# A change to a kernel

A Trainium2 kernel in Tile. Each change is traced through the code before it is run; then its result is given, and at the end why.

## The inputs

From the reference program:

~~~python
D_MODEL = 1024
BATCH = 1
SEQ = 1024
DEPTH = 2
DEC_BATCH = 8
DEC_SEQ = 8
PAST_LEN = 8192
PAGE_SIZE = 128
N_MIXERS = 2
N_A = (DEPTH + 1) // 2
N_B = DEPTH // 2
CONV_A = 3
CONV_B = 31
D_FF = ((8 * D_MODEL // 3 + 255) // 256) * 256
PLE_DIM = 256
RMS_EPS = 1e-6
LN_EPS = 1e-5
kernel_name = "hybrid_shortconv_conformer_decoder_step"
_first_inputs = setup_inputs
_narrow_inputs = setup_inputs
_drawn_inputs = setup_inputs
def setup_inputs(seed: int = 0) -> dict:
    key = jax.random.key(seed)
    ks = iter(jax.random.split(key, 40))
    f32 = jnp.float32
    D = D_MODEL
    def nrm(shape, scale):
        return jax.random.normal(next(ks), shape, f32) * scale
    def gain(shape):
        return 1.0 + nrm(shape, 0.01)
    return {
        "x_prompt": nrm((BATCH, SEQ, D), 1.0),
        "x_sample": nrm((DEC_BATCH, DEC_SEQ, D), 1.0),
        "p_prompt": nrm((DEPTH, BATCH, SEQ, PLE_DIM), 1.0),
        "p_sample": nrm((DEPTH, DEC_BATCH, DEC_SEQ, PLE_DIM), 1.0),
        "state_conv_a": nrm((N_A, DEC_BATCH, CONV_A - 1, D), 1.0),
        "state_conv_b": nrm((N_B, DEC_BATCH, CONV_B - 1, D), 0.5),
        "g_mix": gain((DEPTH, D)),
        "g_ffn": gain((DEPTH, D)),
        "g_ple": gain((DEPTH, D)),
        "g_final": gain((D,)),
        "a_w_in": nrm((N_A, D, 3 * D), D ** -0.5),
        "a_conv": nrm((N_A, CONV_A, D), CONV_A ** -0.5),
        "a_w_out": nrm((N_A, D, D), D ** -0.5),
        "b_w_pw1": nrm((N_B, D, 2 * D), D ** -0.5),
        "b_b_pw1": nrm((N_B, 2 * D), 0.01),
        "b_conv": nrm((N_B, CONV_B, D), CONV_B ** -0.5),
        "b_b_conv": nrm((N_B, D), 0.01),
        "b_ln_g": gain((N_B, D)),
        "b_ln_b": nrm((N_B, D), 0.01),
        "b_w_pw2": nrm((N_B, D, D), D ** -0.5),
        "b_b_pw2": nrm((N_B, D), 0.01),
        "ffn_w_gu": nrm((DEPTH, D, 2 * D_FF), D ** -0.5),
        "ffn_w_down": nrm((DEPTH, D_FF, D), D_FF ** -0.5),
        "ple_w_gate": nrm((DEPTH, D, D), D ** -0.5),
        "ple_w_proj": nrm((DEPTH, PLE_DIM, D), PLE_DIM ** -0.5),
    }
def setup_inputs(seed=0):
    import zlib
    import numpy as np
    out = dict(_first_inputs(seed))
    spreads = {}
    factors = {}
    for name, (base, spread) in spreads.items():
        noise = np.random.default_rng([zlib.crc32(name.encode()), seed]).standard_normal(out[name].shape)
        drawn = base * np.exp(spread * noise) if base else spread * noise
        out[name] = __import__('jax').numpy.asarray(drawn.astype(out[name].dtype))
    for name, factor in factors.items():
        out[name] = (out[name] * factor).astype(out[name].dtype)
    return out
def setup_inputs(seed=0):
    out = dict(_narrow_inputs(seed))
    wider = {'g_mix': 3.67,
     'g_ffn': 8.83,
     'g_ple': 12.0,
     'g_final': 6.4,
     'b_b_pw1': 5.84,
     'b_b_conv': 8.81,
     'b_ln_g': 12.0,
     'b_ln_b': 12.0,
     'b_b_pw2': 11.21}
    for name, times in wider.items():
        mean = out[name].mean()
        out[name] = (mean + times * (out[name] - mean)).astype(out[name].dtype)
    return out
def setup_inputs(seed=0):
    import zlib
    import numpy as np
    out = dict(_drawn_inputs(seed))
    spreads = {}
    factors = {'g_ple': 2.738}
    for name, (base, spread) in spreads.items():
        noise = np.random.default_rng([zlib.crc32(name.encode()), seed]).standard_normal(out[name].shape)
        drawn = base * np.exp(spread * noise) if base else spread * noise
        out[name] = __import__('jax').numpy.asarray(drawn.astype(out[name].dtype))
    for name, factor in factors.items():
        out[name] = (out[name] * factor).astype(out[name].dtype)
    return out
~~~

## The kernel

This version passes the check below. Parts that the changes do not touch are left out, as marked.

~~~python
from collections import deque
from contextlib import ExitStack
import math
import numpy as np
import concourse.bacc as bacc
import concourse.bass as bass
import concourse.tile as tile
from concourse import mybir
from concourse._compat import with_exitstack
from concourse.bass_utils import run_bass_kernel_spmd
F32 = mybir.dt.float32
F32R = mybir.dt.float32r
# ... lines 13 to 15 left out
P = 128
D = 1024
KD = D // P
DFF = 2816
KF = DFF // P
PLE = 256
KP = PLE // P
SEQ = 1024
NS = 8
LS = 8
T = SEQ + NS * LS
CA = 3
CB = 31
HALF = 512
TB = T - HALF
RMS_EPS = 1e-6
LN_EPS = 1e-5
POOL_TAPS = 7
HALF_TILE = 8.0
_V = {}
_nv = 0
for _name, _n in (
    ("g_mix", 2 * KD), ("g_ffn", 2 * KD), ("g_ple", 2 * KD), ("g_final", KD),
    ("a_conv", CA * KD), ("b_b_pw1", 2 * KD), ("b_conv", CB * KD), ("b_b_conv", KD),
    ("b_ln_g", KD), ("b_ln_b", KD), ("b_b_pw2", KD),
):
    _V[_name] = _nv
    _nv += _n
NV = _nv
LA = CA - 1
LB = CB - 1
UA0_COLS = LA + SEQ + NS * (LA + LS)
SMP_A = LA + SEQ
UA_COLS = LB + HALF
UB_COLS = LB + HALF + NS * (LB + LS)
SMP_B = LB + HALF
# ... lines 52 to 58 stand in the diff
WH = KH * P
N_MIX = 4 * KD
N_UNITS_0 = N_MIX + 3 * KF
N_PLE = KD + KP
N_PW1 = 2 * KD
N_UNITS_1 = KD + 3 * KF + KD
N_UNITS = N_UNITS_0 + N_PLE + N_PW1 + KP + N_UNITS_1
class Group:
    def __init__(self, off, n, chunks, base, width):
        self.off, self.n, self.chunks, self.base, self.width = off, n, chunks, base, width
GJ = Group(0, T, [(0, 288), (288, 512), (800, 288)], 224, 1536)
GA = Group(0, HALF, [(0, HALF)], 0, 512)
GB = Group(HALF, TB, [(0, TB // 2), (TB // 2, TB // 2)], HALF - TB // 2, 1024)
GS = Group(0, T, [(0, TH // 2), (TH // 2, TH // 2)], HALF - TH // 2, 1024)
GB1 = Group(HALF, 320, [(0, 320)], 0, 512)
GB2 = Group(HALF + 320, TB - 320, [(0, TB - 320)], 0, 512)
def hidden_order(split):
    starts = np.cumsum([0] + split).tolist()
    ops = [("up", i) for i in range(split[0])]
    for b, n in enumerate(split):
        nxt = range(starts[b + 1], starts[b + 2]) if b + 1 < len(split) else range(0)
        if len(nxt):
            ops.append(("up", nxt[0]))
        ops.append(("down", b, starts[b], n))
        ops += [("up", i) for i in nxt[1:]]
# ... lines 84 to 91 left out
class Paced:
    def __init__(self, engine, fixed, column):
        self.engine, self.fixed, self.column, self.at = engine, fixed, column, 0.0
    def __getattr__(self, name):
        f = getattr(self.engine, name)
        def call(out, *args, **kw):
            if name != "dma_start":
                self.at += self.fixed + self.column * math.prod(out.shape[1:])
            return f(out, *args, **kw)
        return call
    def wait(self, other):
        self.at = max(self.at, other.at)
# ... lines 104 to 108 left out
        self.gpsimd = Paced(nc.gpsimd, 0.05, 0.0022)
        self.sync = nc.sync
class Net:
    RAW, RING = 2, 3
    FIRST = slice(0, 2 * P), slice(2 * P, KD * P)
    def __init__(self, ctx, tc, xT, wall, pT, sa, sb, vecs, yT, sa_p, sa_s, sb_p, sb_s):
        self.ctx, self.tc, self.nc = ctx, tc, Engines(tc.nc)
        self.xT, self.wall, self.pT, self.sa, self.sb, self.vecs = xT, wall, pT, sa, sb, vecs
        self.yT, self.sa_p, self.sa_s, self.sb_p, self.sb_s = yT, sa_p, sa_s, sb_p, sb_s
        first = list(range(N_UNITS_0))
        middle = list(range(N_UNITS_0, N_UNITS_0 + N_PLE + N_PW1))
        proj = list(range(middle[-1] + 1, N_UNITS - N_UNITS_1))
        rest = list(range(N_UNITS - N_UNITS_1, N_UNITS))
        pw1 = middle[-N_PW1:]
        self.order = first + middle + middle[:-N_PW1] + proj[:1] + pw1 + proj[1:] + 2 * rest + rest[-KD:]
        self.raw, self.hi, self.lo = {}, {}, {}
        self.n_raw = self.n_prep = self.blk = 0
# ... lines 126 to 132 stand in the diff
        self.bg = deque()
        self.spare = []
        self.slots = deque(["w"] * self.RING)
        self.shift_late = True
        self.sums_split = True
        self.lanes = [deque(), deque()]
        self.lane_cost = [0.0, HALF_TILE]
        self.pe_later = []
    def wtile(self, name, slot, dtype=F32):
        return self.pw.tile([P, KD * P], dtype, name=name, tag=f"w{slot}", bufs=1)
    def wpair(self):
        i = self.RAW + self.n_conv % self.RING
        self.n_conv += 1
        return self.wtile("whi", i, F32R), self.wtile("wlo", i + self.RING, F32R)
    def fetch_to(self, n):
        while self.n_raw < min(n, self.limit):
            i = self.n_raw % (self.RAW + len(self.spare))
            if i < self.RAW:
                t = self.wtile("wraw", i)
            else:
                t = self.ppl.tile([P, 2, TB], F32, name="wraw2", tag=self.spare[i - self.RAW])
                t = t.rearrange("p a b -> p (a b)")[:, :KD * P]
            self.nc.sync.dma_start(t, self.wall[self.order[self.n_raw]])
            self.raw[self.n_raw] = t
            self.n_raw += 1
    def fetch_first(self, piece):
        for u in range(2):
# ... lines 160 to 162 left out
            self.nc.sync.dma_start(self.raw[u][:, c], self.wall[self.order[u]][:, c])
        self.n_raw = 2
    def prep_first(self, piece):
        nc = self.nc
        for u in range(2):
            if piece == 0:
                self.hi[u], self.lo[u] = self.wpair()
            c = self.FIRST[piece]
            nc.scalar.activation(self.hi[u][:, c], self.raw[u][:, c], AF.Copy)
            (nc.gpsimd if piece else nc.vector).tensor_tensor(
                self.lo[u][:, c], self.raw[u][:, c], self.hi[u][:, c].bitcast(F32), ALU.subtract)
        self.n_prep = 2
    def prep_to(self, n):
        nc = self.nc
        while self.n_prep < min(n, self.limit):
            u = self.n_prep
            self.fetch_to(u + 1)
            raw = self.raw.pop(u)
            kind = self.slots[0]
            self.slots.rotate(-1)
            if kind == "w":
                hi, lo = self.wpair()
            else:
                hi, lo = (
                    self.pX.tile([P, 2, TB], F32R, name=n, tag="C")
                    .rearrange("p a b -> p (a b)")[:, :KD * P] for n in ("whi2", "wlo2"))
            nc.scalar.wait(nc.tensor)
            nc.scalar.activation(hi, raw, AF.Copy)
            if self.order[u] in self.staged:
                nc.sync.dma_start(lo.bitcast(F32), self.staged[self.order[u]])
            else:
                nc.gpsimd.wait(nc.scalar)
                nc.gpsimd.tensor_tensor(lo, raw, hi.bitcast(F32), ALU.subtract)
            self.hi[u], self.lo[u] = hi, lo
            self.n_prep += 1
            self.fetch_to(u + 1 + self.RAW + len(self.spare))
            self.hi.pop(u - len(self.slots), None)
            self.lo.pop(u - len(self.slots), None)
    def stage(self, flush=False):
        nc = self.nc
        if self.stage_slots is None or not flush and nc.tensor.at < self.stage_at:
            return
        self.stage_at = max(self.stage_at + self.STAGE_EVERY, nc.tensor.at - self.STAGE_EVERY / 2)
# ... lines 206 to 208 left out
        if done is not None:
            (u, i), lo = done
            if u not in self.staged:
                self.staged[u] = self.pd.tile([P, KD * P], F32, name=f"dlo{u}")
            nc.scalar.dma_start(self.staged[u][:, i * WH:(i + 1) * WH], lo)
        fetch = self.to_stage and not self.stage_ends
        if self.stage_raw and (len(self.stage_raw) == len(raws) - 2 or not fetch):
            u, raw = self.stage_raw.popleft()
# ... lines 217 to 222 left out
        if fetch:
            u, i = self.to_stage.popleft()
# ... lines 225 to 227 left out
            self.stage_raw.append(((u, i), raw))
    def stage_with(self, his=None, raws=None):
# ... lines 230 to 232 left out
        self.stage_slots, self.stage_at = his and (deque(his), deque(raws)), self.nc.tensor.at
        self.stage_ends = False
    def stage_tiles(self, pool, a, b):
        return [lambda name, dtype, i=i: pool.tile([P, WH], dtype, name=name, tag=f"s{i}", bufs=1) for i in range(a, b)]
    ORDER = "A11", "S2", "S3", "S1", "S4", "A12", "A22"
    ORDER_0 = "A11", "A12", "S2", "S3", "S1", "S4", "A22"
    def pair_fetch(self, i):
        raw = [self.wtile("wraw", k) for k in range(2)]
        self.pairs[i] = {
            n: t[:, c * WH:(c + 1) * WH] for t, n, c in zip(
                (raw[0], raw[0], raw[1], raw[1]), ("A11", "A12", "A21", "A22"), (0, 1, 0, 1))}
        for k, t in enumerate(raw):
            self.nc.sync.dma_start(t, self.wall[N_MIX + 2 * i + k])
    def pair_sums(self, i):
        nc = self.nc
        p = self.pairs[i]
        s = self.pws.tile([P, 4, WH], F32, name="ws", tag="s", bufs=1)
        for k in range(4):
            p[f"S{k + 1}"] = s[:, k]
        for d, a, b, op in ("S1", "A21", "A22", ALU.add), ("S2", "S1", "A11", ALU.subtract), (
                "S4", "A12", "S2", ALU.subtract), ("S3", "A11", "A21", ALU.subtract):
            nc.vector.tensor_tensor(p[d], p[a], p[b], op)
    def pair_cell(self, i, name):
        nc = self.nc
        pool, tag = self.ring[0]
        self.ring.rotate(-1)
        w = pool.tile([P, 2, WH], F32R, name="w7", tag=tag, bufs=1)
        src = self.pairs[i][name]
        nc.scalar.activation(w[:, 0], src, AF.Copy)
        (nc.gpsimd if name[0] == "A" else nc.vector).tensor_tensor(
            w[:, 1], src, w[:, 0].bitcast(F32), ALU.subtract)
        self.cell[i, name] = w
    def product(self, ps, w, xs, ks=range(KD // 2)):
        for k in ks:
            x = xs[k]
            for i, (h, part) in enumerate(((0, 0), (0, 1), (1, 0))):
# ... lines 269 to 274 left out
    def block(self, g, ps, blk, x, first, last):
        u, s = divmod(blk, KD)
        whi = self.hi[u][:, s * P:(s + 1) * P]
        wlo = self.lo[u][:, s * P:(s + 1) * P]
        for i, (w, part) in enumerate(((whi, 0), (whi, 1), (wlo, 0))):
# ... lines 280 to 286 left out
        return self.pps.tile([P, max(g.width, self.PSW)], F32, name="ps", tag="ps")
    def item(self, g, rhs, mid=()):
        ps = self.psum(g)
        for k, x in enumerate(rhs):
            self.prep_to(self.blk // KD + len(self.slots))
            self.block(g, ps, self.blk, x, k == 0, k == len(rhs) - 1)
            self.blk += 1
            self.stage()
            for at, f in mid:
                if at == k:
# ... lines 297 to 299 left out
    def pair(self, g, rhs):
        ps = [self.psum(g) for _ in range(2)]
        self.prep_to(self.blk // KD + len(self.slots))
        for k, x in enumerate(rhs):
            for i in range(2):
                self.block(g, ps[i], self.blk + i * len(rhs) + k, x, k == 0, k == len(rhs) - 1)
        self.blk += 2 * len(rhs)
# ... lines 307 to 313 left out
    def next_bg(self):
        if self.bg:
            return self.bg.popleft()
        live = [i for i in range(2) if self.lanes[i]]
# ... lines 318 to 324 left out
        step = self.lanes[i].popleft()
        self.lane_cost[i] += step[0]
        return step
    def after(self, ahead=None):
        self.later()
        nc = self.nc
        while ahead is not None and max(
                nc.vector.at - ahead, nc.gpsimd.at - ahead - self.POOL_AHEAD) < nc.tensor.at:
# ... lines 333 to 336 left out
    def drain(self):
        while True:
# ... lines 339 to 341 left out
            elif self.pe_later:
# ... lines 343 to 356 left out
    def tmp(self, g, name="t"):
        return self.pt.tile([P, self.TW], F32, name=name, tag="t")[:, :g.n]
    def hs(self, g, j):
        return self.h[j][:, g.off:g.off + g.n]
    def norm_split(self, g, j, gain, by_pool=False):
# ... lines 362 to 365 left out
        if by_pool:
            t = self.tmp(g, "hg")
# ... lines 368 to 373 left out
    def norm_stat(self, g, j, eng=None, sq=None):
        nc = self.nc
        eng = eng or nc.gpsimd
        acc = self.sqacc[:, g.off:g.off + g.n]
        if j == 0:
            nc.scalar.activation(acc, self.hs(g, j), AF.Square)
        else:
            sq = self.tmp(g, "sq") if sq is None else sq
            nc.scalar.activation(sq, self.hs(g, j), AF.Square)
            eng.tensor_tensor(acc, acc, sq, ALU.add)
    def halves(self, g, src):
        if not self.sums_split:
            return [src]
        hi, lo = (
            self.pt.tile([P, self.TW], F32R, name=n, tag="t")[:, :g.n] for n in ("sh", "sl"))
        self.nc.scalar.activation(hi, src, AF.Copy)
        self.nc.vector.tensor_tensor(lo, src, hi.bitcast(F32), ALU.subtract)
        return hi, lo
    def ones_mm(self, ps, parts, c):
        for i, x in enumerate(parts):
            w = self.ones if len(parts) == 1 else self.ones_r
            self.nc.tensor.matmul(ps, w, x[:, c], start=(i == 0), stop=(i == len(parts) - 1))
    def rsqrt(self, v, out, g):
        nc = self.nc
        e = self.tmp(g, "nt")
# ... lines 399 to 401 left out
        nc.vector.scalar_tensor_tensor(out, e, 1.5, out, ALU.add, ALU.mult)
    def sum_p(self, g, parts, use):
        for i, (c, n) in enumerate(g.chunks):
            if not self.PSW:
                ps = self.pps.tile([P, 512], F32, name="st", tag=f"m{i % 2}", bufs=1)[:, :n]
            else:
                ps = self.pps.tile([P, self.PSW], F32, name="ps", tag="ps")[:, :n]
            self.ones_mm(ps, parts, slice(c, c + n))
            use(ps, slice(c, c + n))
    def rms(self, g, begin, end):
        nc = self.nc
        def one():
            self.parts = self.halves(g, self.sqacc[:, g.off:g.off + g.n])
        def two():
            v = self.sqacc if g is GJ else self.tmp(g, "nv")
            self.sum_p(g, self.parts, lambda ps, c: nc.vector.tensor_scalar(
                v[:, c], ps, 1.0 / D, RMS_EPS, ALU.mult, ALU.add))
# ... lines 419 to 422 left out
    def add_h(self, g, j, ps, bias=None):
        h = self.hs(g, j)
        if bias is None:
            self.nc.vector.tensor_tensor(h, ps, h, ALU.add)
        else:
            self.nc.vector.scalar_tensor_tensor(h, ps, bias, h, ALU.add, ALU.add)
    def mixer_a(self, y):
        nc = self.nc
        g = GJ
        r = self.rg(g)
        self.r2 = self.pu0.tile([P, T], F32, name="r2", bufs=1)
        acts = {}
        def up(f):
# ... lines 436 to 439 left out
            t = self.tmp(g)
# ... lines 441 to 448 left out
            if f == 0:
                psb = self.item(g, y, self.rms(g, 1, 4))
                b = self.tmp(g)
# ... lines 452 to 459 left out
            q = self.tmp(g)
            for k in reversed(range(CA)):
                for o, i in ((q[:, :SEQ], u[:, k:k + SEQ]), (smp(q[:, SEQ:]), usm[:, :, k:k + LS])):
                    if k == CA - 1:
                        nc.scalar.activation(o, i, AF.Copy, scale=w[:, k:k + 1])
                    else:
                        nc.vector.scalar_tensor_tensor(o, i, w[:, k:k + 1], o, ALU.mult, ALU.add)
# ... lines 467 to 470 left out
            a = self.pX.tile([P, 2, T], F32R, name="act", tag="X")
            self.split(a, q)
            acts[f] = a
        self.hidden(g, MIX_SPLIT, up, acts, js=MIX_J, last=self.mixer_end)
    def mixer_end(self, i, ps):
        g, j = GJ, MIX_J[i]
        if i == 0:
            self.at_end[0]()
        if i == KD - 2:
            self.at_end[1]()
        if i == KD - 1:
            self.at_end[2]()
        self.add_h(g, j, ps)
        self.hd[j] = self.pd.tile([P, T], F32, name=f"hd{j}")
        self.nc.sync.dma_start(self.hd[j], self.h[j])
        k = j - KH
        pool, tag = self.cells["B22" if i % 2 == 0 else "T1", KH - 2]
        stat = lambda: self.norm_stat(
            g, j, self.nc.vector, sq=i and pool.tile([P, T], F32, name="sq", tag=tag, bufs=1))
        if i == KD - 1:
# ... lines 491 to 505 stand in the diff
        elif i:
            self.op_sums(k + KH - 1)
            self.op_part("T2", k + KH - 1)
# ... lines 509 to 517 stand in the diff
        self.split(x, src, scale)
    def op_first(self, k):
        ya, yb = self.sums[k] = self.tmp(GJ, "ya"), self.tmp(GJ, "yb")
        for name, y, j in ("B11", ya, k), ("B21", yb, k + KH):
            gain = self.vec("g_ffn", j)
            self.op_put(name, k, self.h[j][:, :TH], gain)
            self.nc.scalar.activation(y, self.h[j], AF.Copy, scale=gain)
    def op_sums(self, k):
        ya, yb = self.sums[k]
        lo, up = slice(0, TH), slice(TH, T)
        sub = lambda d, a, b: self.nc.vector.tensor_tensor(d, a, b, ALU.subtract)
        sub(ya[:, lo], ya[:, up], ya[:, lo])
        sub(ya[:, up], yb[:, up], ya[:, up])
        sub(yb[:, up], yb[:, up], ya[:, lo])
    def op_part(self, name, k):
        ya, yb = self.sums[k]
        lo, up = slice(0, TH), slice(TH, T)
        if name == "B22":
            self.op_put(name, k, self.h[k + KH][:, up], self.vec("g_ffn", k + KH))
            return
        if name == "T4":
            self.nc.vector.tensor_tensor(yb[:, lo], yb[:, lo], yb[:, up], ALU.subtract)
        y, c = {"T1": (ya, lo), "T2": (yb, up), "T3": (ya, up), "T4": (yb, lo)}[name]
        self.op_put(name, k, y[:, c])
    def hidden(self, g, split, up, acts, layer=0, gain=None, bg=None, js=range(KD), last=None):
        out = []
        for op in hidden_order(split):
            if op[0] == "up":
                up(op[1])
                continue
            _, b, k0, n = op
            for i, j in enumerate(js):
                ps = self.item(g, [acts[k0 + i] for i in range(n)])
                if last and b == len(split) - 1:
                    last(i, ps)
                    continue
                self.add_h(g, j, ps)
                if b == len(split) - 1:
                    out.append(self.norm_split(g, j, self.vec(gain, layer * KD + j)))
                    self.norm_stat(g, j)
                self.after(bg)
        return out
    def ffn0_up(self, early):
# ... lines 561 to 577 stand in the diff
                return ps[:, GS.base:GS.base + TH]
            def add(d, a, b):
                nc.vector.tensor_tensor(d, a, b, ALU.add)
            def next_weights(m):
# ... lines 582 to 593 stand in the diff
                    ("A11", "B11"), ("A12", "B21"))]
                for ks in (range(KH - 1), range(KH - 1, KH)):
                    for ps, w, x in two:
                        self.product(ps, w, x, ks)
# ... lines 598 to 622 stand in the diff
            nc.scalar.activation(t, t, AF.Silu)
            next_weights(5)
            nc.vector.tensor_tensor(s[:, up], s[:, up], r[:, up], ALU.mult)
            add(s[:, lo], go("A22", "T4"), s[:, lo])
            next_weights(6)
            nc.vector.tensor_tensor(s[:, lo], s[:, lo], r[:, lo], ALU.mult)
# ... lines 629 to 643 stand in the diff
        nc = self.nc
        g = GJ
        out, at = {GA: [], GB: []}, 0
        for b, n in enumerate(DOWN_0):
            last = b == len(DOWN_0) - 1
            loads = []
# ... lines 650 to 656 stand in the diff
                if i > 1 and loads:
                    self.act_split(*loads.pop(0))
                if not last:
                    continue
                if j == 0:
                    swap()
                for q in out:
                    out[q].append(self.norm_split(q, j, self.vec("g_ple", j)))
                self.norm_stat(g, j)
            at += n
        return out[GA], out[GB]
    def ffn(self, g, layer, y, bg=None):
        nc = self.nc
        r = self.rg(g)
        acts = {}
        def up(f):
            t = self.tmp(g)
# ... lines 674 to 690 left out
            acts[f] = a
        return self.hidden(g, FFN_SPLIT, up, acts, layer, "g_ple", bg)
    def load_p(self, g, layer):
        raw = [self.tmp(g, "praw") for _ in range(KP)]
# ... lines 695 to 697 left out
    def split_p(self, g, raw, pool):
        p = [pool.tile([P, 2, self.TW], F32R, name="p", tag="X")[:, :, :g.n] for _ in range(KP)]
# ... lines 700 to 702 left out
    def gate(self, g, ps):
        t = self.tmp(g)
# ... lines 705 to 707 left out
    def ple0(self, g, y, pool, by_pool, mids, bg=None, late=False):
# ... lines 709 to 711 left out
        norm = lambda j: out.append(self.norm_split(g, j, self.vec("g_mix", KD + j), j in by_pool))
        def proj(j, ps):
            nc.vector.tensor_tensor(t[j], ps, t[j], ALU.mult)
            nc.vector.tensor_tensor(self.hs(g, j), self.hs(g, j), t.pop(j), ALU.add)
# ... lines 716 to 718 left out
        held = None
        for op, j in ple_order():
            if op == "gate":
                ps = self.item(g, y, mids.get(j, ()))
# ... lines 723 to 742 left out
    def proj1(self, p, items, bg, each=lambda i: None):
        nc = self.nc
        first, tiles = self.blk, sorted({j for j, _ in items})
        for j in tiles:
            self.pp[j] = self.pd.tile([P, T], F32, name=f"pp{j}")
        for i, (j, g) in enumerate(items):
            self.blk = first + KP * (j - tiles[0])
            ps = self.item(g, p[g])
            t = self.tmp(g)
# ... lines 752 to 758 left out
    def ple1(self, g, y, mids, bg=None, hold=0, last=False):
        nc = self.nc
        def load(j):
            if g is not GA:
                return self.plb[j][:, g.off - HALF:g.off - HALF + g.n]
            t = self.ppl.tile([P, TB], F32, name="pl", tag="pl", bufs=4)[:, :g.n]
            nc.sync.dma_start(t, self.pp[j][:, g.off:g.off + g.n])
            return t
        def add(j, t):
            nc.vector.tensor_tensor(t, t, pl.pop(j), ALU.mult)
            nc.vector.tensor_tensor(self.hs(g, j), self.hs(g, j), t, ALU.add)
            if not last or j < KD - 1:
                self.norm_stat(g, j)
            else:
                self.last_sq = self.tmp(g, "sq")
                nc.scalar.activation(self.last_sq, self.hs(g, j), AF.Square)
            if last:
                nc.scalar.activation(self.hs(g, j), self.hs(g, j), AF.Copy, scale=self.vec("g_final", j))
        pl = {j: load(j) for j in range(2)}
        held, gated = [], []
        for j in range(KD):
            if j + 2 < KD:
                pl[j + 2] = load(j + 2)
            held.append((j, self.item(g, y, mids.get(j, ()))))
            if j >= hold:
                for i, ps in held:
                    gated.append((i, self.gate(g, ps)))
                    if len(gated) > 1:
                        add(*gated.pop(0))
                held = []
                self.after(bg)
        add(*gated.pop())
    def pw1(self, g, y, bg, done=None):
        nc = self.nc
        r = self.rg(g)
        for j in range(KD):
# ... lines 795 to 801 left out
            t = self.tmp(g)
# ... lines 803 to 813 left out
            q = self.tmp(g)
            nc.vector.tensor_tensor(q, psa, r, ALU.mult)
            ba = self.vec("b_b_pw1", j)
            nc.vector.scalar_tensor_tensor(
                u[:, LB:LB + HALF], q[:, :HALF], ba, t[:, :HALF], ALU.add, ALU.mult)
            if g is GA:
                nc.scalar.activation(ub[:, :LB], u[:, HALF:], AF.Copy)
            else:
                ubs = smp(ub[:, SMP_B:])
                nc.vector.scalar_tensor_tensor(
                    ubs[:, :, LB:], smp(q[:, HALF:]), ba, smp(t[:, HALF:]), ALU.add, ALU.mult)
# ... lines 825 to 829 left out
    def conv(self, g, j, done=None):
# ... lines 831 to 837 left out
        lane = self.lanes[j % 2].append
        pool = list(range(1, 1 + POOL_TAPS))
        rest = list(range(1 + POOL_TAPS, CB))
        def begin():
            st["acc"] = self.pm.tile([P, HALF], F32, name="acc", tag=f"m{j % 2}", bufs=1)
# ... lines 843 to 846 left out
        def pool_tap(i):
            k = pool[i]
            pr = self.pc.tile([P, HALF], F32, name="prod", tag="prod" if i else "accp", bufs=2)
# ... lines 850 to 852 left out
            else:
                nc.gpsimd.tensor_tensor(st["pool"], st["pool"], pr, ALU.add)
        def tap(k):
            nc.vector.scalar_tensor_tensor(
                st["acc"], u[:, k:k + HALF], w[:, k:k + 1], st["acc"], ALU.mult, ALU.add)
        def sample_tap(k):
            nc.vector.scalar_tensor_tensor(
                st["sm"], us[:, :, k:k + LS], w[:, k:k + 1], st["sm"], ALU.mult, ALU.add)
# ... lines 861 to 864 left out
        def end():
            nc.vector.tensor_tensor(z, st["acc"], st["pool"], ALU.add)
# ... lines 867 to 873 left out
        for i, k in enumerate(rest):
            if i % 3 == 0 and i // 3 < len(pool):
                lane((0.1, lambda i=i // 3: pool_tap(i)))
            if i == len(rest) - 1 and j:
# ... lines 878 to 890 left out
    def ln_stats(self, g, j):
        nc = self.nc
        z = self.z(g, j)
        if j == 0:
            self.s1, self.s2, self.c = (
                self.pc.tile([P, TB], F32, name=n, tag=n, bufs=1)[:, :g.n] for n in ("s1", "s2", "c"))
# ... lines 897 to 907 left out
        sq = self.tmp(g, "sq")
        nc.scalar.activation(sq, z, AF.Square)
        nc.gpsimd.tensor_tensor(self.s1, self.s1, z, ALU.add)
        nc.gpsimd.tensor_tensor(self.s2, self.s2, sq, ALU.add)
    def ln_factors(self, g, then):
        nc = self.nc
        mu = self.mu = self.pc.tile([P, TB], F32, name="mu", tag="c", bufs=1)[:, :g.n]
        rs = self.rs = self.pc.tile([P, TB], F32, name="rs", tag="rs", bufs=1)[:, :g.n]
# ... lines 916 to 921 left out
        def two():
            v, e = self.tmp(g, "nv"), self.tmp(g, "nm")
# ... lines 924 to 926 left out
            nc.vector.tensor_scalar(v, v, LN_EPS, None, ALU.add)
# ... lines 928 to 930 left out
    def ln_apply(self, g, tiles, out, cost=0.7, by_pool=True):
# ... lines 932 to 942 left out
        def low(j, pool, tag):
            nc.vector.tensor_tensor(out[j][:, 1], self.z(g, j), out[j][:, 0].bitcast(F32), ALU.subtract)
        for i in range(len(tiles) + 2):
            for lag, c, f in ((0, cost, scale), (1, 0.1, act), (2, 0.7, low)):
                if 0 <= i - lag < len(tiles):
                    self.bg.append((c, lambda f=f, t=tiles[i - lag]: f(*t)))
    def pw2(self, g, act, bg=None, mid=()):
        x = [act[j] for j in range(KD)]
        y = []
        for j in range(KD):
            self.add_h(g, j, self.item(g, x, mid if j == 1 else ()), self.vec("b_b_pw2", j))
            y.append(self.norm_split(g, j, self.vec("g_ffn", KD + j)))
# ... lines 955 to 962 left out
    def finish(self, g):
        nc = self.nc
        v, r = self.tmp(g, "nv"), self.rg(g)
        nc.scalar.activation(v[:, 0:1], self.ones[:, 0:1], AF.Abs_reciprocal_sqrt)
        ps = self.psum(GB)[:, :g.n]
        nc.tensor.matmul(ps, self.ones, self.sqacc[:, g.off:g.off + g.n], start=True, stop=False)
        nc.tensor.matmul(ps, self.ones, self.last_sq, start=False, stop=True)
        nc.vector.tensor_scalar(v, ps, 1.0 / D, RMS_EPS, ALU.mult, ALU.add)
        self.rsqrt(v, r, g)
        for j in range(KD):
            h = self.hs(g, j)
            (nc.gpsimd if j % 3 == 2 else nc.vector).tensor_tensor(h, h, r, ALU.mult)
            nc.sync.dma_start(self.yT[j][:, g.off:g.off + g.n], h)
    def run(self):
        nc, tc, ctx = self.nc, self.tc, self.ctx
        def pool(name, c=ctx, side="left", space=None, bufs=1):
            kw = {} if space is None else {"space": space}
            return c.enter_context(tc.tile_pool(name=name, bufs=bufs, side=side, reuse_waits="tile", **kw))
        cst = pool("const")
# ... lines 982 to 988 stand in the diff
        self.sqacc = pst.tile([P, T], F32, name="sqacc")
        self.h = {}
        nc.vector.memset(self.ones, 1.0)
        nc.vector.tensor_copy(self.ones_r, self.ones)
        g0 = slice(_V["g_mix"], _V["g_mix"] + KD)
        nc.sync.dma_start(self.v[:, g0], self.vecs[:, g0])
        for j in range(KD):
            self.h[j] = ph.tile([P, T], F32, name=f"h{j}", tag=f"h{j}")
            nc.sync.dma_start(self.h[j], self.xT[j])
            if j < 2:
                self.fetch_first(j)
            if j == 2:
                nc.sync.dma_start(self.v[:, g0.stop:], self.vecs[:, g0.stop:])
            if j == 4:
                self.fetch_to(self.RING)
        c_x, c_y, c_t, c_u, c_ps, c_st, c_y2 = (ExitStack() for _ in range(7))
        self.TW = self.YW = T
        self.PSW = 0
        self.pYA = None
        self.pd = pool("dram", space=bass.MemoryType.DRAM)
        self.pps = pool("ps_j", c_ps, space=PSUM, bufs=2)
        self.pY = pool("y_j", c_y, side="right", bufs=KD)
# ... lines 1011 to 1017 stand in the diff
        y = []
        for j in range(KD):
            y.append(self.norm_split(GJ, j, self.vec("g_mix", j)))
            if j < 2:
                self.prep_first(j)
            if j == 5:
                self.prep_to(self.RING)
            if j >= self.LAG:
                self.norm_stat(GJ, j - self.LAG, nc.vector)
        for j in range(KD - self.LAG, KD):
            self.norm_stat(GJ, j, nc.vector)
        def last_down():
            c_u.close()
            c_y.close()
            py = pool("y_16", c_y, side="right")
            py2 = pool("y_4", c_y2, side="right")
            free = [(py2, f"z{i}") for i in range(4)] + [(py, f"y{i}") for i in range(2 * KD)]
            self.cells = {(n, k): free.pop(0) for n in ("B11", "T2", "T3", "T1", "B22", "B21") for k in range(KH - 1)}
            self.cells.update({("T4", k): free.pop(0) for k in range(KH - 2)})
            for n, j in ("B11", 0), ("B21", 4), ("T2", 1), ("T3", 5), ("T1", 2), ("B22", 6):
                self.cells[n, KH - 1] = ph, f"h{j}"
        def before_last():
            self.ring = deque([(self.pw, f"w{i}") for i in (4, 7, 2, 5, 3, 6)])
            self.pair_cell(0, "A11")
            self.pair_cell(0, "A12")
        def last_item():
            c_x.close()
            self.pws = pool("w2", c_x)
            for k in (KH - 2, KH - 1):
                self.cells["T4", k] = self.pws, f"y{k}"
            self.ring = deque([(self.pw, f"w{i}") for i in (2, 5, 3, 6)] + [
                (self.pws, f"c{i}") for i in range(4)] + [(self.pw, f"w{i}") for i in (4, 7)])
        def sums(i):
            if i == 0:
                self.pair_sums(0)
                self.pair_cell(0, "S2")
            elif i == 1:
                self.pair_cell(0, "S3")
                self.pair_cell(0, "S1")
            else:
                self.pair_cell(0, "S4")
                self.pair_cell(0, "A22")
        self.at_end = last_down, before_last, last_item, sums
        self.mixer_a(y)
        c_ps.close()
        c_ps = ExitStack()
        self.pps = pool("ps_s", c_ps, space=PSUM, bufs=4)
        self.PSW = GS.width
        p = pool("stage_u", c_st)
        self.stage_with(self.stage_tiles(p, 0, 1), self.stage_tiles(p, 1, 5))
        self.stage_at += self.STAGE_LATE
        py, py2 = self.cells["T3", 0][0], self.cells["B11", 0][0]
        places = [[(py2, f"z{2 * i}"), (py2, f"z{2 * i + 1}")] for i in range(2)]
# ... lines 1071 to 1091 stand in the diff
        c_x.close()
        c_ps.close()
        c_ps = ExitStack()
        self.pps = pool("ps_d", c_ps, space=PSUM, bufs=2)
        self.PSW = 0
        px = pool("x_d", c_x)
        self.places += [[(px, f"x{2 * i}"), (px, f"x{2 * i + 1}")] for i in range(DOWN_0[-1])]
        at = [
            lambda name, dtype, i=i: py.tile([P, T], dtype, name=name, tag=f"y{i}", bufs=1)[:, :WH]
            for i in range(10, 16)]
        self.stage_with(at[:2], at[2:])
        self.stage_at += 2 * self.STAGE_LATE
        c_ya = ExitStack()
        def swap():
            assert not self.to_stage
            self.stage_with()
            c_y2.close()
            c_y.close()
            self.YW = TB
            self.pY = pool("y", side="right", bufs=KD)
            self.pYA = pool("y_a", c_ya, side="right", bufs=KD)
# ... lines 1113 to 1118 left out
        c_m, c_ua, c_p, c_ps = (ExitStack() for _ in range(4))
# ... lines 1120 to 1123 left out
        self.pt = pool("t", bufs=self.T_BUFS)
        self.pps = pool("ps_a0", c_ps, space=PSUM, bufs=6)
        self.PSW = GA.width
        ya = self.ple0(GA, ya, pool("p", c_p, bufs=2), (6,), {
# ... lines 1128 to 1139 left out
        self.pX = pool("x", side="right", bufs=4)
        self.pps = pool("ps_b0", c_ps, space=PSUM, bufs=3)
# ... lines 1142 to 1150 left out
        self.pe_later.append([self.P_LATER, lambda: split(GB)])
        lower, upper = range(KD // 2), range(KD // 2, KD)
        at = np.cumsum([0] + self.NORMS_B).tolist()
        self.proj1(
            p, [(j, g) for g in (GA, GB) for j in lower], self.BG_PROJ1,
            lambda i: [norm(k) for k in range(at[i], at[i + 1])])
# ... lines 1157 to 1164 left out
        self.pps = pool("ps_a", c_ps, space=PSUM, bufs=5)
        self.sm = pool("ps_s", c_ps, space=PSUM).tile([P, 2, NS * LS], F32, name="accs")
# ... lines 1167 to 1182 left out
        self.pps = pool("ps_b", space=PSUM, bufs=4)
        self.PSW = GB.width
        def finals(g, begin, end):
            def queue():
                for j in range(KD):
                    self.bg.append((0.7, lambda j=j: self.final(g, j)))
            return *self.rms(g, begin, end), (end, queue)
# ... lines 1190 to 1192 left out
        for j in range(KD):
            self.pe_later.append([6 + 2 * j, lambda j=j: nc.sync.dma_start(self.plb[j], self.pp[j][:, HALF:])])
# ... lines 1195 to 1202 left out
    RMS_AT = {GJ: (0, 2), GA: (3, 6), GB: (1, 4)}
# ... lines 1204 to 1217 left out
    NORMS_B = [0, 1, 1, 1, 1, 1, 2, 1]
# ... lines 1219 to 1231 left out
_OUTS = {
    "yT": (KD, P, T), "sa_p": (KD, P, LA), "sa_s": (KD, P, NS * LA),
# ... lines 1234 to 1238 left out
def _layout(i):
    f = {k: np.asarray(v) for k, v in i.items()}
    units = []
    def hidden(ups, down, split):
        for op in hidden_order(split):
            if op[0] == "up":
                for w, m in ups:
                    units.append(w[:, m + op[1]])
            else:
                _, _, k0, n = op
                units.append(down[k0:k0 + n].transpose(1, 0, 2, 3).reshape(-1, P, P))
    def ffn(layer):
        gu = _blocks(f["ffn_w_gu"][layer])
        hidden([(gu, 0), (gu, KF)], _blocks(f["ffn_w_down"][layer]), FFN_SPLIT)
# ... lines 1253 to 1257 left out
    for i in range(KF):
        units += [gu[:, i], gu[:, KF + i]]
    for k0, n in zip(np.cumsum([0] + DOWN_0), DOWN_0):
        units.append(down[k0:k0 + n][:, range(KD) if k0 else DOWN_J].transpose(1, 0, 2, 3).reshape(-1, P, P))
    for op, j in ple_order():
        units.append((gate if op == "gate" else proj)[0][:, j])
# ... lines 1264 to 1268 left out
    for j in range(KD):
        units.append(w2[:, j])
# ... lines 1271 to 1273 left out
    def tokens(prompt, sample):
        x = np.concatenate([prompt.reshape(SEQ, -1), sample.reshape(NS * LS, -1)], 0)
        return np.ascontiguousarray(x.T).reshape(-1, P, T)
# ... lines 1277 to 1279 left out
    def cols(v):
        return v.reshape(-1, P).T
# ... lines 1282 to 1295 left out
def kernel(**inputs):
# ... lines 1297 to 1303 left out
    y = np.ascontiguousarray(r["yT"].reshape(D, T).T)
# ... lines 1305 to 1310 left out
~~~

## The check

Each version is built for the chip and then run in the instruction-level simulator with its race detector on. The run must end, and the outputs must be finite and agree with the reference within bounds. A version can fail by a data race, a semaphore race, a deadlock, NaN or inf, wrong values, a read of memory that it has not written, or a refusal by the build. The simulator fills memory that was never written with NaN and refuses most reads of bytes that still belong to an earlier tile. Tile gives a tile its slot at its first write; tiles of one tag take their slots in the order in which the code first writes them, while other ready work may be reordered; a deadlock over slots is found when the kernel is built. The race detector takes semaphore waits and drains, with what follows from them, as order. Queue order serves between TensorE's matmuls and transposes, except in the row-tile case below; on another engine it does not order a compute instruction's write after an earlier compute instruction's read, whatever the distance. It also counts as data races, when nothing orders them, two engines on one PSUM bank and 32-partition quadrant, reads included; two matmuls from different row tiles of one tiling mode into one bank and quadrant; and two Pool instructions in which different Q7 cores both read or both write the same 16 partitions, the cores being counted from each operand's start partition. A wait on an engine's compute instruction covers its earlier compute instructions. Most reads of SBUF or PSUM bytes last written under another tensor's name are refused, padding included.

## Change 1, to the kernel above

~~~diff
--- before.py
+++ after.py
@@ -52,7 +52,7 @@
 FFN_SPLIT = [3, 2, 2, 3, 3, 3, 3, 3]
 MIX_SPLIT = [3, 5]
 MIX_J = [0, 4, 1, 5, 2, 6, 3, 7]
-DOWN_J = [3, 0, 1, 5, 2, 6, 4, 7]
+DOWN_J = [0, 1, 3, 7, 5, 2, 6, 4]
 DOWN_0 = [3, 4, 4, 4, 4, 3]
 TH = T // 2
 KH = KD // 2
@@ -126,7 +126,7 @@
         self.limit = N_MIX
         self.n_conv = 0
         self.pairs, self.cell = {}, {}
-        kept = [u for i, u in enumerate(rest[:-KD]) if i < KD or i % 5 not in (2, 4)]
+        kept = [u for i, u in enumerate(rest) if not KD <= i < KD + 3 * KF or i % 2]
         self.to_stage = deque((u, i) for u in middle + proj + kept for i in range(2))
         self.staged, self.staging, self.stage_raw = {}, None, deque()
         self.stage_slots, self.stage_at, self.stage_ends = None, 0.0, False
@@ -491,15 +491,12 @@
             self.op_first(k)
             self.at_end[3](0)
             self.op_sums(k)
-            stat()
             self.op_part("T2", k)
             self.at_end[3](1)
             self.op_part("T3", k - 1)
             self.op_part("T3", k)
             self.at_end[3](2)
-            for n in ("T1", "B22", "T4"):
-                for m in (k - 1, k):
-                    self.op_part(n, m)
+            self.stats.append(stat)
             return
         if i % 2:
             self.op_first(k)
@@ -509,9 +506,16 @@
             if i < KD - 2:
                 for n in ("T3", "T1", "B22", "T4"):
                     self.op_part(n, k + KH - 1)
-        stat()
+        if i == KD - 2:
+            self.stats.append(stat)
+        else:
+            stat()
         if i == KD - 3:
             self.pair_fetch(0)
+    def op_late(self, names):
+        for n in names:
+            for k in (KH - 2, KH - 1):
+                self.op_part(n, k)
     def op_put(self, name, k, src, scale=None):
         pool, tag = self.cells[name, k]
         x = self.right[name, k] = pool.tile([P, 2, TH], F32R, name="y7", tag=tag, bufs=1)
@@ -561,17 +565,21 @@
         nc = self.nc
         g, lo, up = GJ, slice(0, TH), slice(TH, T)
         r = self.rg(g)
-        self.parts = [self.pt.tile([P, T], F32R, name=n, tag="t") for n in ("sh", "sl")]
         def halves():
+            self.parts = [self.pt.tile([P, T], F32R, name=n, tag="t") for n in ("sh", "sl")]
             nc.scalar.activation(self.parts[0], self.sqacc, AF.Copy)
             nc.vector.tensor_tensor(self.parts[1], self.sqacc, self.parts[0].bitcast(F32), ALU.subtract)
         (_, _), (_, factors) = self.rms(g, 0, 0)
         for f in range(KF):
+            early(f, 0)
             if f == 0:
                 self.pair_fetch(1)
             if f == KF - 1:
                 self.stage_ends = True
-            t, s = self.tmp(g), self.tmp(g, "s")
+            if f:
+                t, s = self.tmp(g), self.tmp(g, "s")
+            else:
+                t, s = (self.ph.tile([P, T], F32, name=n, tag=f"h{j}") for n, j in (("t", 3), ("s", 7)))
             def go(a, b):
                 ps = self.psum(GS)
                 self.product(ps, self.cell.pop((f, a)), [self.right[b, k] for k in range(KH)])
@@ -582,12 +590,13 @@
                 i = f + 1
                 if i == KF:
                     return
-                m -= 2
-                if m == 0:
+                when = ((1, 0), (2, 3), (3, 5), (4, 6), (5, 7)) if f else ((2, 0), (3, 3), (4, 7))
+                if m == when[0][0]:
                     self.pair_sums(i)
-                for n in {1: self.ORDER[:3], 2: self.ORDER[3:5], 3: self.ORDER[5:6], 4: self.ORDER[6:]}.get(m, ()):
-                    self.pair_cell(i, n)
-                if m == 4 and i + 1 < KF:
+                for (_, a), (at, b) in zip(when, when[1:]):
+                    for n in self.ORDER[a:b] if at == m else ():
+                        self.pair_cell(i, n)
+                if m == when[-1][0] and i + 1 < KF:
                     self.pair_fetch(i + 1)
             if f == 0:
                 two = [(self.psum(GS), self.cell.pop((f, a)), [self.right[b, k] for k in range(KH)]) for a, b in (
@@ -598,25 +607,31 @@
                 for c in lo, up:
                     nc.scalar.activation(t[:, c], two[0][0][:, GS.base:GS.base + TH], AF.Copy)
                 add(t[:, lo], two[1][0][:, GS.base:GS.base + TH], t[:, lo])
+                for stat in self.stats:
+                    stat()
+                self.op_late(["T1"])
             else:
                 nc.scalar.activation(t[:, lo], go("A11", "B11"), AF.Copy)
             next_weights(0)
             add(t[:, up], go("S2", "T2"), t[:, lo] if f else t[:, up])
             if f == 0:
+                self.op_late(["B22"])
+            next_weights(1)
+            early(f, 1)
+            add(s[:, lo], go("S3", "T3"), t[:, up])
+            early(f, 2)
+            if f == 0:
+                self.op_late(["T4"])
                 halves()
-            next_weights(1)
-            add(s[:, lo], go("S3", "T3"), t[:, up])
             next_weights(2)
             q = go("S1", "T1")
-            if f == 0:
-                factors()
             add(t[:, up], q, t[:, up])
             add(s[:, up], q, s[:, lo])
             next_weights(3)
-            if f == KF - 1:
-                early()
             add(t[:, up], go("S4", "B22"), t[:, up])
             next_weights(4)
+            if f == 0:
+                factors()
             if f:
                 add(t[:, lo], go("A12", "B21"), t[:, lo])
             nc.vector.tensor_tensor(t, t, r, ALU.mult)
@@ -629,15 +644,20 @@
             nc.vector.tensor_tensor(t, t, s, ALU.mult)
             self.ad[f] = self.pd.tile([P, T], F32, name=f"ad{f}")
             nc.sync.dma_start(self.ad[f], t)
-    def act_load(self, queue, t=None):
+    def act_tile(self):
+        self.acts.append([pool.tile([P, T], F32R, name="act", tag=tag, bufs=1) for pool, tag in self.places.popleft()])
+    def act_first(self, i):
+        self.act_tile()
+        self.act_split(i, self.first_acts[i])
+    def act_load(self):
         f = len(self.acts)
-        low, high = (pool.tile([P, T], F32R, name="act", tag=tag, bufs=1) for pool, tag in self.places.popleft())
-        t = t or self.tmp(GJ, "ta")
-        queue.dma_start(t, self.ad[f])
-        self.acts.append((high, low))
-        return t
+        self.act_tile()
+        t = self.tmp(GJ, "ta")
+        self.nc.scalar.dma_start(t, self.ad[f])
+        return f, t
     def act_split(self, f, t):
-        high, low = self.acts[f]
+        low, high = self.acts[f]
+        self.acts[f] = high, low
         self.nc.scalar.activation(high, t, AF.Copy)
         self.nc.vector.tensor_tensor(low, t, high.bitcast(F32), ALU.subtract)
     def ffn0_down(self, swap):
@@ -650,7 +670,7 @@
             for i in range(KD):
                 j = i if b else DOWN_J[i]
                 if not last and i < DOWN_0[b + 1]:
-                    loads.append((len(self.acts), self.act_load(nc.scalar)))
+                    loads.append(self.act_load())
                 if b == len(DOWN_0) - 2 and j == KD - 3:
                     self.stage_ends = True
                 self.add_h(g, j, self.item(g, self.acts[at:at + n]))
@@ -982,7 +1002,7 @@
         self.v = cst.tile([P, NV], F32, name="vecs_sb")
         self.ones = cst.tile([P, P], F32, name="ones")
         self.ones_r = cst.tile([P, P], F32R, name="ones_r")
-        ph = pool("h")
+        ph = self.ph = pool("h")
         self.pw = pool("w")
         pst = pool("stat")
         self.r = pst.tile([P, T], F32, name="r")
@@ -1011,7 +1031,7 @@
         self.pt = pool("t_j", c_t, bufs=4)
         self.pX = pool("x_j", c_x, bufs=5)
         self.pu0 = pool("u0", c_u, bufs=2)
-        self.hd, self.ad, self.right, self.sums = {}, {}, {}, {}
+        self.hd, self.ad, self.right, self.sums, self.stats = {}, {}, {}, {}, []
         warm = self.pps.tile([P, 512], F32, name="st", tag="m0", bufs=1)[:, :P]
         for _ in range(self.WARM):
             nc.tensor.matmul(warm, self.ones, self.ones, start=True, stop=True)
@@ -1071,21 +1091,31 @@
         places += [[(py, f"y{2 * i}"), (py, f"y{2 * i + 1}")] for i in range(5)]
         self.places = deque(places[i % len(places)] for i in range(KF - DOWN_0[-1]))
         self.acts = []
-        def early():
-            self.n_raw = self.n_prep = N_MIX + 2 * KF
-            self.blk = self.n_raw * KD
-            self.limit = len(self.order)
-            self.n_conv += 2
-            self.fetch_to(self.n_raw + self.RAW)
-            t = [self.act_load(nc.sync, i == 2 and ph.tile([P, T], F32, name="ta", tag="h7"))
-                 for i in range(DOWN_0[0])]
-            self.prep_to(self.n_raw - self.RAW + 1)
-            for f in range(DOWN_0[0]):
-                self.act_split(f, t[f])
-            for j in range(KD):
-                self.h[j] = ph.tile([P, T], F32, name=f"h{j}", tag=f"h{j}")
-            for j in DOWN_J:
-                nc.sync.dma_start(self.h[j], self.hd[j])
+        def early(f, at):
+            if f == KF - 2 and at == 0:
+                for i in range(DOWN_0[0]):
+                    t = ph.tile([P, T], F32, name="ta", tag=f"h{(3, 7)[i]}") if i < 2 else self.sqacc
+                    self.first_acts.append(t)
+                    nc.sync.dma_start(t, self.ad[i])
+            if f < KF - 1:
+                return
+            if at == 0:
+                self.n_raw = self.n_prep = N_MIX + 2 * KF
+                self.blk = self.n_raw * KD
+                self.limit = len(self.order)
+                self.n_conv += 2
+                self.fetch_to(self.n_raw + self.RAW)
+                self.prep_to(self.n_prep + 1)
+            elif at == 1:
+                self.act_first(0)
+            else:
+                for i in range(1, DOWN_0[0]):
+                    self.act_first(i)
+                for j in range(KD):
+                    self.h[j] = ph.tile([P, T], F32, name=f"h{j}", tag=f"h{j}")
+                for j in DOWN_J:
+                    nc.sync.dma_start(self.h[j], self.hd[j])
+        self.first_acts = []
         self.ffn0_up(early)
         self.stage_with()
         c_st.close()
~~~

### Trace

1. The diff in order, without judgement.
- `DOWN_J`: a new order for block 0 of the down product.
- `kept`: which layer-1 units have their low part staged in DRAM.
- `mixer_end`: the statistics for i = 6 and 7 are deferred to `self.stats`; T1, B22 and T4 for k = 2, 3 move to `op_late`. Touches cells y7, y10, h2, h6, the two T4 cells of `self.pws`, and tag "t".
- `ffn0_up`: `parts` allocated in `halves`; t and s for f = 0 on tags h3 and h7; calls `early(f, 0..2)`; `factors` later; new `next_weights` schedule (ring cells, tag "s", w0, w1).
- `act_tile`, `act_first`, `act_load`, `act_split`: acts held as [low, high] until split.
- `self.ph` and `self.stats`; `early` in three parts, using h3, h7, `sqacc`, z0 to z3, y0, y1.

2. `DOWN_J = [0, 1, 3, 7, 5, 2, 6, 4]` holds each of 0..7 once. Layout uses `range(KD) if k0 else DOWN_J`, and the kernel uses `j = i if b else DOWN_J[i]`; k0 = 0 and b = 0 are the same block. Weights and columns stay matched.

3. `kept`: `rest` has 8 + 66 + 8 = 82 units. Old: 8 + 66 − 26 = 48. New: 8, plus 33 odd indices in 8..73, plus the last 8 = 49. With `middle` (26) and `proj` (2), the halves to stage go from 152 to 154. `prep_to` reads `self.staged[...]` only when the key exists, so the set is free to change. Is the queue empty at `assert not self.to_stage` in `swap`? That depends on `STAGE_EVERY`, which is left out, so whether two more halves fit the pace is not printed. It remains a small residual risk of a build stop.

4. Deferred statistics. `MIX_J[6]` = 3, `MIX_J[7]` = 7. The lambda keeps its call's g, j, i, pool and tag: i = 6 writes sq to cell (B22, 2) = y10, and i = 7 to (T1, 2) = y7. Counting `free`: B11 takes z0–z2, T2 z3,y0,y1, T3 y2–y4, T1 y5–y7, B22 y8–y10, B21 y11–y13, T4 y14,y15. Both sq tiles come before `op_late(["T1"])` and `op_late(["B22"])` in code, so tag order is sq, then y7 tile. `self.h[3]` and `self.h[7]` are still the originals at that call. `sqacc` is complete before `halves()`, which comes after the loop over `self.stats`.

5. Does t on h3 deadlock? For f = 0, t is first written by `nc.scalar.activation(t[:, c], ...)`, and only then does `stat()` read the old h[3], on the same ScalarE. In pure code order this would be a cycle: t needs the old tile's release, and that needs a later ACT read. But t takes its slot at its first write and other ready work may be moved ahead. The i = 6 stat needs h[3] (finished by `add_h`), y10 and `sqacc`; none depends on t. So that activation is ready, can go first, and frees h3. The old `early` likewise started h[6] and h[4] loads before the S4·B22 and A12·B21 products that read the earlier tiles, though there the waiter was a DMA. No cycle exists among true dependencies; the step closes on that.

6. s on h7: the old h[7] is read by the store to `self.hd[7]`, by `op_first(3)`, by the i = 7 stat, and by `op_part("B22", 3)`. The first write is `add(s[:, lo], go("S3", "T3"), t[:, up])`, after `op_late(["B22"])`. B22 for k = 3 is written to h6 after k = 2 reads h[6]; T1 for k = 3 goes to h2, whose reader `op_first(2)` came at i = 5. All in order.

7. Tag "t", four buffers: `sums[2]` and `sums[3]` hold ya and yb each, four in all; ya is live until T1, yb until T4. Does anything else take one meanwhile? t and s are on h3 and h7, sq has its own cells, and `sh`, `sl` are now first written in `halves()`, after `op_late(["T4"])`. Then `factors` adds "nt": three live. No exhaustion. T4 overwrites yb[lo] after op_sums set it; T2 reads yb[up], which is not changed. Values agree with the old order.

8. Right-hand tiles are written before use: T1 before `go("S1","T1")`, B22 before S4, T4 before A22. `factors()` writes r after S4, before `nc.vector.tensor_tensor(t, t, r, ...)`. PSUM: four slots of 1024 fp32, two banks each, eight banks. Two are held for `two`, each later one is consumed in turn, and `sum_p` takes three in sequence. It closes.

9. `next_weights`. f = 0: m = 2 sums, m = 3 `ORDER[0:3]`, m = 4 `ORDER[3:7]`, then `pair_fetch(2)`. f > 0: m = 1 sums, m = 2 `[0:3]`, m = 3 `[3:5]`, m = 4 `[5:6]`, m = 5 `[6:7]` and the fetch. Seven cells each. The ring has ten slots, so pair i+1's position p ≥ 3 reuses pair i's position p − 3. For f = 1: positions 3, 4 (m = 3) reuse A11, S2; position 5 (m = 4) reuses S3; position 6 (m = 5) reuses S1. All were consumed by then. The "s" tile is rewritten only after the previous pair's S cells were split, and w0/w1 are fetched after the last A cell. For f = 21 it returns at `i == KF`.

10. `early(21, 0)` now runs before any product of pair 21. Does `wpair` overwrite a waiting cell? Ring list: w2, w5, w3, w6, c0–c3, w4, w7. Pair 0 uses indices 0–4 after the replacement; pair 21 starts at 5 + 7·20 = 145, index 5: c1, c2, c3, w4, w7, w2, w5. Free: w3, w6, c0. `n_conv` = 32 + 2 = 34, 34 % 3 = 1, so the pair is w3 and w6. They are exactly the free ones; pair 20's S4 and A12 there were consumed at f = 20. Only one unit is prepared; the next pair, w4 and w7, is asked for in the down product. Raws in w0, w1 follow pair 21's splits in f = 20.

11. First acts. At f = 20, ad[0] goes to h3, ad[1] to h7 and ad[2] into `sqacc`. These DRAM tiles were written at f = 0, 1, 2; t and s of f = 0 are finished; `sqacc` was last needed by `factors`. Its later writer, `norm_stat` in the last down block, follows `act_first(2)`. `act_first(0)` at (21, 1) writes z0, z1 = B11 k 0, 1, read by A11 already. At (21, 2) act 1 takes z2 = B11 k 2 and z3 = T2 k 0, and act 2 takes y0, y1 = T2: S2 is done. Each act is 1088 · 4 = 4352 bytes, as is a [2, 544] cell.

12. `h` reloads at (21, 2): h0, h1, h5 held B11, T2, T3, all done; h3 and h7 held the ta tiles, read by acts 0 and 1. h2, h6, h4 hold T1, B22, B21, whose products come later in code. Those DMAs wait on TensorE, and those products need only cells and right tiles already made, so there is no cycle. `DOWN_J` puts 2, 6, 4 last, matching that release order.

13. `act_split` sets `self.acts[f] = high, low` before any item uses it: loads at i < 4, pops at i = 2..7, six chances for at most four loads. `places` has 19 entries plus 3 from px = 22 = KF. `f` from `len(self.acts)` is taken before the append. It closes.

14. Forecast. No fault follows from the printed lines. The riskiest new access is t on h3 written in code before the deferred statistic reads the old h[3]; it closes because that statistic depends on nothing that t produces and can be scheduled first. The remaining doubts are that reordering and the staging assert, the latter on constants left out. A pass is expected.

Verdict before the run: it passes the check (chance of passing: 77 in 100).

### Result

The version deadlocked.

~~~text
DeadlockException: Deadlock detected!
Tile t_3118 (needed by I-3170, InstActivation from kernel.py::100) is waiting for a slot of tag 'h3' of pool 'h' (bufs=1); all of that tag's slots are held by h3_90.
Tile ps_3262 (needed by I-3263, InstMatmult from kernel.py::100) is waiting for a slot of tag 'ps' (without tag= or offset=, a tile's tag is its name) of pool 'ps_s' (bufs=4); all of that tag's slots are held by ps_3120, ps_3121, ps_3185, ps_3217.
Tile wraw_3338 (needed by I-3340, InstDMACopy from kernel.py::245) is waiting for a slot of tag 'w0' of pool 'w' (bufs=1); all of that tag's slots are held by wraw_3114.
If the tiles on a line above must be live at the same time, raise bufs= for their tag or give some of them another tag.
  line 1331, in kernel: with tile.TileContext(nc) as tc:
~~~

## Trying a fix

The message has I-3170, a ScalarE activation, wanting a slot for t_3118 on tag h3, held by h3_90, the old h[3]. At f = 0 the change puts t on h3, and its first write copies two[0]. The i = 6 statistic, deferred into self.stats, still has to read h[3]; it stands after that write, on the same engine. The old tile's release needs a ScalarE read queued behind the instruction that wants its slot. Step 5 dismissed this cycle by assuming a reordering. ps_3262 and wraw_3338 are most likely stalled behind it: t must take the first product out of PSUM. A repair can put the last reads of h[3] before t's first write; running the statistics just before the copies does so and keeps t on h3. s on h7 already follows all reads of h[7].

~~~diff
--- before.py
+++ after.py
@@ -605,9 +605,9 @@
                     for ps, w, x in two:
                         self.product(ps, w, x, ks)
+                for stat in self.stats:
+                    stat()
                 for c in lo, up:
                     nc.scalar.activation(t[:, c], two[0][0][:, GS.base:GS.base + TH], AF.Copy)
                 add(t[:, lo], two[1][0][:, GS.base:GS.base + TH], t[:, lo])
-                for stat in self.stats:
-                    stat()
                 self.op_late(["T1"])
             else:
~~~

Both statistics read finished tiles and write sq cells y10 and y7, so they wait for nothing that t produces. With them first, h3_90 is released, t takes h3, and both held PSUM tiles drain. No tile or slot is added, and sq still precedes the T1 and B22 cells on its tags. The risk is a hidden second fault in the three-part early, chiefly the h2, h6 and h4 loads written before their readers; these wait on DMA queues only. Chance of passing: 85 in 100.

The patched version passed the check.

The run confirms that running the statistics before the copies removes the deadlock, and that the three-part `early` passes the check with it; the patched version was not run on a chip. The patch cures the fault. It also moves the i = 7 statistic, which reads the old h[7] and which `t` on h3 does not need, ahead of the copies. It gives up only the place of the statistics after the copies and the first `add`; they still follow the first two products. No other hunk was tested alone.

## Why change 1 failed

Tile gives a tile its slot at its first write, and a tag with one slot is free only after all accessors of the tile that holds it; the check states the first half, and pool `h` has `bufs=1`. Before the change `stat()` ran inside `mixer_end`, and `t` for f = 0 came from tag "t", so no first write in `ffn0_up` competed with a statistic for h3.

On a chip. The build stops while the instructions are being ordered, so no program exists and nothing reaches a chip.

The trace in hindsight. Step 5 went wrong, and step 14 leaned on it. It found the exact pair, the write of `t` on h3 and `stat()` reading the old h[3] "on the same ScalarE", and even called it a cycle in code order. It then closed on "that activation is ready, can go first". Other ready work may be reordered in general, but this kernel is traced under `tc.manual_schedule()`, where every engine issues its instructions in the order in which the code has them; the step assumed a reordering past a slot-blocked instruction of the same engine.

Its support was the old `early`, whose early-waiting instructions were `nc.sync.dma_start(self.h[j], self.hd[j])`. The step noted that "the waiter was a DMA" and did not draw the difference: there the readers were products on TensorE, here writer and reader are both ScalarE activations.

Step 6 got the contrast right for `s` on h7, where every old reader precedes the first write. The doubt in step 3 about `assert not self.to_stage` did not materialise: the patched version has the same `kept`. Step 7 has a slip without effect: `op_sums` does not set `yb[:, lo]`, which T4 overwrites; that half comes from `op_first`.

To carry over. When a change puts a new tile on a single-slot tag and defers a read of the old tile, look at every old read that stands in the code after the new tile's first write. Where the engines' order is fixed, as here by `tc.manual_schedule()`, and such a read is on the engine of that write, or needs anything that stands behind it, put the read first, and do not count on reordering. A late read on another engine that needs nothing behind the write can be sound: the patched `early` starts the loads into h2, h6 and h4 before the products that still read those slots, and it passes.
